# A change to a kernel

A Trainium2 kernel in Tile. Each change is traced through the code before it is run; then its result is given, and at the end why.

## The inputs

From the reference program:

~~~python
D_MODEL = 2048
BATCH = 1
SEQ = 512
DEPTH = 1
GRID_W = 64
CTX_LEN = 256
M_HEADS = 4
M_V = D_MODEL // 2
M_DV = M_V // M_HEADS
M_QK = M_V // 2
M_DQK = M_QK // M_HEADS
M_CHUNK = 64
R_W = D_MODEL // 2
R_N = 64
R_HEADS = R_W // R_N
R_LORA_W = 64
R_LORA_A = 64
R_LORA_G = 160
D_MIX = M_V + R_W
SPLIT_SIZES = (M_QK, M_QK, M_V, M_V, 4 * M_HEADS, R_W, R_W, R_W, 2 * R_LORA_W, 2 * R_LORA_A, R_LORA_G)
N_IN = 2 * M_QK + 2 * M_V + 4 * M_HEADS + 3 * R_W + 2 * R_LORA_W + 2 * R_LORA_A + R_LORA_G
D_FF = ((8 * D_MODEL // 3 + 255) // 256) * 256
NORM_EPS = 1e-6
GN_EPS = 64e-5
kernel_name = "hybrid_mlstm_rwkv7_prefix_dit_block"
_first_inputs = setup_inputs
_narrow_inputs = setup_inputs
~~~

The reference program's inputs, by name, type and shape:

~~~text
x: float32 [1, 512, 2048]
c: float32 [1, 2048]
ctx: float32 [1, 256, 2048]
c_ctx: float32 [2048]
w_mod: float32 [1, 2048, 12288]
b_mod: float32 [1, 12288]
g_norm1: float32 [1, 2048]
g_norm2: float32 [1, 2048]
w_in: float32 [1, 2048, 6576]
m_conv_w: float32 [1, 3, 1024]
m_conv_b: float32 [1, 1024]
m_gate_b: float32 [1, 4, 4]
m_norm_g: float32 [1, 1024]
r_w0: float32 [1, 2, 1024]
r_w_up: float32 [1, 2, 64, 1024]
r_a0: float32 [1, 2, 1024]
r_a_up: float32 [1, 2, 64, 1024]
r_g_up: float32 [1, 160, 1024]
r_k_k: float32 [1, 1024]
r_k_a: float32 [1, 1024]
r_r_k: float32 [1, 16, 64]
r_gn_w: float32 [1, 1024]
r_gn_b: float32 [1, 1024]
w_out: float32 [1, 2048, 2048]
f_w_up: float32 [1, 2048, 5632]
f_w_gate: float32 [1, 2048, 5632]
f_conv_w: float32 [1, 3, 3, 5632]
f_conv_b: float32 [1, 5632]
f_w_down: float32 [1, 5632, 2048]
g_final: float32 [2048]
~~~

## The kernel

This version passes the check below. Parts that the changes do not touch are left out, as marked.

~~~python
import math
import numpy as np
import concourse.bass as bass
import concourse.tile as tile
from concourse import mybir
F32 = mybir.dt.float32
F32R = mybir.dt.float32r
AF = mybir.ActivationFunctionType
ALU = mybir.AluOpType
PSUM = bass.MemoryType.PSUM
DRAM = bass.MemoryType.DRAM
P = 128
D = 2048
KT = D // P
NX = 512
NC_ = 256
GW = 64
GH = NX // GW
DFF = 5632
FT = DFF // P
GF = 4
NG = FT // GF
MH = 4
DV = 256
NPAIR = 8
CH = 64
EH = math.exp(-0.5)
QS = 128 ** -0.5
NEG = -1.0e30
OQ, OK, OV, OO, OG = 0, 512, 1024, 2048, 3072
OR, OKR, OVR = 3088, 4112, 5136
OLW, OLA, OLG = 6160, 6288, 6416
T_MISC, T_LW, T_LA, T_R, T_KR, T_Q, T_K, T_O, T_LG = 0, 1, 2, 3, 11, 19, 23, 27, 35
NCM = 36
_vn = [("bmod", 96), ("g1", 16), ("g2", 16), ("gf", 16), ("cw", 24), ("cb", 8), ("mng", 8), ("w0", 16),
       ("a0", 16), ("rkk", 8), ("rka", 8), ("rrk", 8), ("gnb", 8), ("gb", 1)]
VO = {}
_o = 0
for _n, _c in _vn:
    VO[_n] = _o
    _o += _c
NV = _o
GCOL = {}
for _h in range(MH):
    GCOL[_h] = _h
    GCOL[32 + _h] = 4 + _h
    GCOL[64 + _h] = 8 + _h
    GCOL[96 + _h] = 12 + _h
LGCOL = [c for c in range(P) if c not in GCOL][:32]
AHEAD = 3000
AHEAD_X = 3000
NEARLY = 2
WPARTS = 2
WRAW = 3
WBUF = 3
CTX_AT = (2, 4)
RX_AT = 2
MOD_PRIO = 0
GPB = 1
EVB = 3
GATES_AT = 0
LATE = (1,1,1,1,1,1,1,1)
LATE_H = (1,1,1,1)
HEAD_AT = (7, 7, 7, 7)
CHAIN_H = 0
FIN_H = 4
EARLY_AT = (2,3,3,3)
TCOPT = dict(schedule_with_timeline_sim=True)
class K:
    pass
def body(tc, A, dbg=None):
    nc = tc.nc
    pe, dve, act, pool, sp = nc.tensor, nc.vector, nc.scalar, nc.gpsimd, nc.sync
    dbg = dbg or {}
    cnt = [0]
    def nm(s):
        cnt[0] += 1
        return f"{s}_{cnt[0]}"
    class Pool:
        def __init__(self, name, **kw):
            self.cm = tc.tile_pool(name=name, bufs=1, reuse_waits="tile", **kw)
            self.p = self.cm.__enter__()
        def __call__(self, tag, shape, bufs=1, dt=F32):
            return self.p.tile(list(shape), dt, tag=tag, name=nm(tag), bufs=bufs)
        def close(self):
            self.cm.__exit__(None, None, None)
    dr_cm = tc.tile_pool(name="dr", bufs=1, space=DRAM)
    dr = dr_cm.__enter__()
    ps_cm = tc.tile_pool(name="ps", bufs=1, space=PSUM)
# ... lines 90 to 92 left out
    hp = Pool("hp")
    sm = Pool("sm")
    PB = {"acc": 2, "pre": 2, "ct": 1, "R": 3}
    def PS(tag, shape):
        return ps.tile(list(shape), F32, tag=tag, name=nm(tag), bufs=PB[tag])
    def DT(tag, shape, bufs=1):
        return dr.tile(list(shape), F32, tag=tag, name=nm(tag), bufs=bufs)
    def dump(name, ap):
        if name in dbg:
            sp.dma_start(dbg[name], ap)
    def cload(name, shape):
        t = cst("c_" + name, shape)
        sp.dma_start(t, A[name])
        return t
    rk = Pool("rk")
    rp = Pool("rp")
    cvec = rp("r_up", [P, KT, 2])
    sp.dma_start(cvec, A["cvec"])
    ones = cload("ones", [P, P])
# ... lines 112 to 125 left out
    def V(name, j=0, n=1):
        o = VO[name] + j
        return vecs[:, o:o + n]
    cpad = rp("r_kr", [P, KT, 32])
    pool.memset(cpad, 0.0)
    act.activation(cpad[:, :, 0:2], cvec, AF.Silu)
    csil = cst("csil", [P, KT])
    pool.tensor_copy(csil, cpad[:, :, 0])
    mod = cst("mod", [P, 96])
    modc = cst("modc", [P, 32])
    wm_tags = [("r_Gp", GPB), ("r_KR", 1), ("r_BK", 1), ("t_X", 1), ("t_Y", 1)]
    wm_i = [0]
    def ada_chunk(j):
        pt = PS("pre", [P, 512])
        def part(k, wm):
            c = k % 4
            pe.matmul(pt[32 * c:32 * c + 32, :], cpad[:, k, :], wm, start=k < 4, stop=k >= 12, tile_position=(0, 32 * c))
        for q in range(0, 8, 4):
            wm = hp("H", [P, 2, 2, 512], 8)
            sp.dma_start(wm, A["wmod"][j, q:q + 2].rearrange("q p g n -> p q g n"))
            for i in range(4):
                part(2 * q + i, wm[:, i // 2, i % 2, :])
            for i in range(2, 4):
                tg, nb = wm_tags[wm_i[0] % len(wm_tags)]
                wm_i[0] += 1
                wm = rp(tg, [P, 2, 512], nb)
                sp.dma_start(wm, A["wmod"][j, q + i])
                for g in range(2):
                    part(2 * (q + i) + g, wm[:, g, :])
        rs = sm("sq", [P, 512], 2)
        act.copy(rs, pt)
        pm = PS("R", [P, 4, 2])
        for i in range(4):
            pe.matmul(pm[:, i, :], rs[:, i * P:(i + 1) * P], selg, start=True, stop=True)
        for i, t in enumerate((mod, modc)):
            dve.tensor_tensor(t[:, 4 * j:4 * j + 4], pm[:, :, i], V("bmod", 4 * j, 4), ALU.add)
    late = []
    ahead_ = [AHEAD]
    def ada_late(j):
        while len(late) >= 2:
            ada_finish(*late.pop(0))
        acc = sm("adacc", [P, 512], 2)
        for k in range(KT):
            if k % 2 == 0:
                wm = am()
                sp.dma_start(wm, A["wmod"][j, k // 2])
            if k == 0:
                dve.tensor_scalar(acc, wm[:, 0], csil[:, k:k + 1], None, ALU.mult)
            else:
                dve.scalar_tensor_tensor(acc, wm[:, k % 2], csil[:, k:k + 1], acc, ALU.mult, ALU.add)
        late.append((j, acc))
    def ada_finish(j, acc):
        pm = PS("pre", [P, 4])
        for i in range(4):
            pe.matmul(pm[:, i:i + 1], acc[:, i * P:(i + 1) * P], ones[:, 0:1], start=True, stop=True)
        dve.tensor_tensor(mod[:, 4 * j:4 * j + 4], pm, V("bmod", 4 * j, 4), ALU.add)
    def ev():
        return sm("ev", [P, 512], EVB)
    def am():
        return sm("am", [P, 2, 512], 1)
    def rsqrt_big(dst, src, scale, eps_ap, n):
        t = ev()
        act.activation(dst, src, AF.Ln, bias=eps_ap, scale=scale)
        act.activation(dst, dst, AF.Exp, scale=-0.5)
        v = sm("sq", [P, 512], 2)
        dve.tensor_scalar(v[:, :n], src, scale, eps_ap, ALU.mult, ALU.add)
        dve.tensor_tensor(t[:, :n], dst, dst, ALU.mult)
        dve.scalar_tensor_tensor(t[:, :n], t[:, :n], -0.5, v[:, :n], ALU.mult, ALU.mult)
        dve.scalar_tensor_tensor(dst, t[:, :n], 1.5, dst, ALU.add, ALU.mult)
    def small_rsqrt(dst, src, scale, eps_ap, n, w):
        t = sm("srs" + w, [P, 8], 2)
        v = sm("srv" + w, [P, 8], 2)
        dve.tensor_scalar(v[:, :n], src, scale, eps_ap, ALU.mult, ALU.add)
        act.activation(t[:, :n], v[:, :n], AF.Ln)
        act.activation(dst, t[:, :n], AF.Exp, scale=-0.5)
        dve.tensor_tensor(t[:, :n], dst, dst, ALU.mult)
        dve.scalar_tensor_tensor(t[:, :n], t[:, :n], -0.5, v[:, :n], ALU.mult, ALU.mult)
        dve.scalar_tensor_tensor(dst, t[:, :n], 1.5, dst, ALU.add, ALU.mult)
    def rstd_of(r, load, n, acc=False):
        pt = PS("pre", [P, 512])
        if acc:
            su = ev()
            for k in range(KT):
                if k == 0:
                    act.activation(su[:, :n], load(k), AF.Square)
                    continue
                sq = sm("sq", [P, 512], 2)
                act.activation(sq[:, :n], load(k), AF.Square)
                dve.tensor_tensor(su[:, :n], su[:, :n], sq[:, :n], ALU.add)
            pe.matmul(pt[:, :n], ones, su[:, :n], start=True, stop=True)
        else:
            for k in range(KT):
                sq = sm("sq", [P, 512], 2)
                act.activation(sq[:, :n], load(k), AF.Square)
                pe.matmul(pt[:, :n], ones, sq[:, :n], start=k == 0, stop=k == KT - 1)
        rsqrt_big(r[:, :n], pt[:, :n], 1.0 / D, BN, n)
        return r
    def split_affine(t, sh, hi, lo):
        act.activation(hi, t, AF.Identity, bias=sh)
        dve.scalar_tensor_tensor(lo, t, sh, hi.bitcast(F32), ALU.add, ALU.subtract)
    def split(t, hi, lo):
        act.copy(hi, t)
        dve.tensor_tensor(lo, t, hi.bitcast(F32), ALU.subtract)
    class HT:
        def __init__(self, n):
            self.n = n
            self.per = 4 * 512 // n
            self.hi, self.lo = [], []
            for _ in range(KT // self.per):
                for l in (self.hi, self.lo):
                    l.append(hp("H", [P, 4, 512], 8, F32R))
        def _v(self, l, k):
            t = l[k // self.per].rearrange("p a b -> p (a b)")
            o = (k % self.per) * self.n
            return t[:, o:o + self.n]
        def h(self, k):
            return self._v(self.hi, k)
        def l(self, k):
            return self._v(self.lo, k)
    def modulated(src, rstd, gsc, sh, H, ks=range(KT)):
        for k in ks:
            t = sm("sq", [P, 512], 2)
            dve.scalar_tensor_tensor(t[:, :H.n], src(k), gsc[:, k:k + 1], rstd[:, :H.n], ALU.mult, ALU.mult)
            split_affine(t[:, :H.n], sh[:, k:k + 1], H.h(k), H.l(k))
    def wload(src, shape):
        n = shape[1] // WPARTS
        his, los = [], []
        with tc.high_priority(ahead_[0]):
            raw = wp("wraw", shape, WRAW)
            if not isinstance(src, list):
                src = [src]
            m = shape[1] // len(src)
            for i, a in enumerate(src):
                sp.dma_start(raw[:, i * m:i * m + m], a)
            for i in range(0, shape[1], n):
                sh = [P, n] + list(shape[2:])
                hi = wp("whi", sh, WBUF, F32R)
                lo = wp("wlo", sh, WBUF, F32R)
                split(raw[:, i:i + n], hi, lo)
                his.append(hi)
                los.append(lo)
        return (lambda i: his[i // n][:, i % n]), (lambda i: los[i // n][:, i % n])
    def proj(src, H, pt=None):
        n = H.n
        if pt is None:
            pt = PS("acc", [P, 512])
        for half in range(2):
            hi, lo = wload(src[half], [P, 8, P])
            for k8 in range(8):
                k = half * 8 + k8
                pe.matmul(pt[:, :n], hi(k8), H.h(k), start=k == 0, stop=False)
                pe.matmul(pt[:, :n], hi(k8), H.l(k), start=False, stop=False)
                pe.matmul(pt[:, :n], lo(k8), H.h(k), start=False, stop=k == KT - 1)
        return pt
    def proj2(srcs, H):
        pts = [PS("acc", [P, 512]) for _ in srcs]
        for half in range(2):
            ws = [wload(src[half], [P, 8, P]) for src in srcs]
            for k8 in range(8):
                k = half * 8 + k8
                for pt, (hi, lo) in zip(pts, ws):
                    pe.matmul(pt, hi(k8), H.h(k), start=k == 0, stop=False)
                    pe.matmul(pt, hi(k8), H.l(k), start=False, stop=False)
                    pe.matmul(pt, lo(k8), H.h(k), start=False, stop=k == KT - 1)
        return pts
    def proj_cm(t, H):
        return proj(A["wcm"][t], H)
    def proj_tm(t, H, evac):
        ntt = H.n // P
        pts = [PS("acc", [P, 512]) for _ in range(ntt // 2)]
        for q in range(4):
            hi, lo = wload(A["wtm"][t, q], [P, 4, 256])
            for k4 in range(4):
                k = q * 4 + k4
                for tt in range(ntt):
                    o = pts[tt // 2][:, (tt % 2) * 256:(tt % 2) * 256 + 256]
                    first = k == 0 and tt % 2 == 0
                    xs = slice(tt * P, tt * P + P)
                    pe.matmul(o, H.h(k)[:, xs], hi(k4), start=first, stop=False, skip_group_check=True)
                    pe.matmul(o, H.l(k)[:, xs], hi(k4), start=False, stop=False, skip_group_check=True)
                    pe.matmul(o, H.h(k)[:, xs], lo(k4), start=False, stop=k == KT - 1, skip_group_check=True)
        for tt in range(ntt):
            evac(tt, pts[tt // 2][:, (tt % 2) * 256:(tt % 2) * 256 + 256])
    kc_d = DT("kc_d", [MH, P, NC_])
    vc_d = DT("vc_d", [MH, 2, P, DV])
    qx_d = DT("qx_d", [MH, P, NX])
    kx_d = DT("kx_d", [MH, P, NX])
    vx_d = DT("vx_d", [MH, 4, P, DV])
    so_d = DT("so_d", [NPAIR, P, NX])
    kr_d = {"c": DT("kr_c", [NPAIR, P, NC_]), "x": DT("kr_x", [NPAIR, P, NX])}
# ... lines 316 to 318 left out
    mi_d = {"c": DT("mi_c", [P, NC_]), "x": DT("mi_x", [P, NX])}
    x1_d = DT("x1_d", [KT, P, NX])
    hmT = DT("hm_d", [NPAIR, P, NX])
    yT = DT("y_d", [NPAIR, P, NX])
    rows_d = DT("rows_d", [2, MH, 4, NX])
    mlast = cst("mlast", [64, 2])
    tokb = cst("tokb", [P, 14, 8])
    em = cst("em", [P, 4, 8])
    RW = {0: slice(0, 4), 1: slice(32, 36)}
    def conv1d(pt, j, n, dst):
        act.activation(dst, pt[:, :n], AF.Identity, bias=V("cb", j), scale=V("cw", 8 + j))
        dve.scalar_tensor_tensor(dst[:, 1:n], pt[:, 0:n - 1], V("cw", j), dst[:, 1:n], ALU.mult, ALU.add)
        dve.scalar_tensor_tensor(dst[:, 0:n - 1], pt[:, 1:n], V("cw", 16 + j), dst[:, 0:n - 1], ALU.mult, ALU.add)
    def scan(out, d0, d1, init, op0, op1):
        dve.tensor_tensor_scan(out, d0, d1, init, op0, op1)
    def hslot(*sizes):
        t = hp("H", [P, 2048], 8)
        o = 0
        for z in sizes:
            yield t[:, o:o + z]
            o += z
        assert o <= 2048
    def gates(seg, n):
        mi, T = (rk("r_y", [P, NX], 2) for _ in range(2))
        lf, b = (sm("adacc", [P, NX], 2)[0:64] for _ in range(2))
        t, mm = T[64:128], T[0:64]
        sp.dma_start(mi[:, :n], mi_d[seg])
# ... lines 346 to 348 left out
        act.activation(t[:, :n], t[:, :n], AF.Ln, bias=B1[64:128])
        dve.scalar_tensor_tensor(lf[:, :n], mi[64:128, :n], 0.0, t[:, :n], ALU.min, ALU.subtract)
        pool.memset(mm, 0.0)
        pool.memset(b, 0.0)
        return mi[0:64], lf, b, mm
    def after_key(d, dst, lf, mi):
        rev = slice(None) if d else slice(None, None, -1)
        scan(dst[:, rev], bconst[RW[d], 4:5].to_broadcast(list(dst.shape)), lf[:, rev], 0.0, ALU.add, ALU.add)
        dve.tensor_tensor(dst, dst, lf, ALU.subtract)
        dve.tensor_tensor(dst, dst, mi, ALU.add)
    def to_tok(cols, srcs):
        pt = PS("pre", [P, 8, 64])
        for j, s in enumerate(srcs):
            pe.transpose(pt[:, j, :], s, ident[0:64, 0:64])
        n = len(srcs)
        for d in range(2):
            act.copy(tokb[:, cols:cols + n, 4 * d:4 * d + 4], pt[:, 0:n, 32 * d:32 * d + 4])
    def gates_ctx():
        mi, lf, b3, mm = gates("c", NC_)
        for d in range(2):
            r = RW[d]
            rev = slice(None, None, -1) if d else slice(None)
            m = mm[r, 0:NC_]
            scan(m[:, rev], lf[r, 0:NC_][:, rev], mi[r, 0:NC_][:, rev], 0.0, ALU.add, ALU.max)
            e = NC_ - 1 if d == 0 else 0
            dve.tensor_copy(mlast[r, 0:1], m[:, e:e + 1])
            after_key(d, b3[r, 0:NC_], lf[r, 0:NC_], mi[r, 0:NC_])
        to_tok(0, [b3[:, 0:128], b3[:, 128:256]])
    def gates_x():
        mi, lf, b2, mm = gates("x", NX)
        for d in range(2):
            r = RW[d]
            rev = slice(None, None, -1) if d else slice(None)
            m = mm[r]
            scan(m[:, rev], lf[r][:, rev], mi[r][:, rev], mlast[r, 0:1], ALU.add, ALU.max)
            for j in range(4):
                bs = slice(128 * j, 128 * j + 128)
                ts_ = slice(128 * j, NX) if d == 0 else slice(0, 128 * j + 128)
                if j % 2 == 0:
                    cp = am()
                cj = cp[:, j % 2][r]
                o, a = cj[:, ts_], lf[r, ts_]
                n = o.shape[-1]
                scan(o[:, rev], bconst[r, 4:5].to_broadcast([4, n]), a[:, rev], 0.0, ALU.add, ALU.add)
                after_key(d, b2[r, bs], lf[r, bs], mi[r, bs])
                dve.tensor_tensor(mi[r, bs], mi[r, bs], cj[:, bs], ALU.subtract)
                dve.tensor_tensor(o, o, m[:, ts_], ALU.subtract)
                sp.dma_start(rows_d[d, :, j, ts_], o)
        to_tok(2, [q[:, 128 * j:128 * j + 128] for q in (mi, b2) for j in range(4)])
        to_tok(10, [mm[:, 128 * j:128 * j + 128] for j in range(4)])
        act.activation(em, tokb[:, 10:14, :], AF.Exp, scale=-1.0)
    def keep(pt, n, dst, fn=None):
        t = ev()
        if fn is None:
            act.copy(t[:, :n], pt[:, :n])
        else:
            act.activation(t[:, :n], pt[:, :n], fn)
        act.dma_start(dst, t[:, :n])
    def mlstm_v(h, H, dst):
        proj_tm(4 + h, H, lambda tt, s: keep(s, DV, dst[h, tt]))
    def mlstm_qk(i, H, dst):
        t = ev()
        conv1d(proj_cm(T_Q + i, H), i, H.n, t[:, :H.n])
        sp.dma_start(dst[i % 4], t[:, :H.n])
    def mlstm_head(h, early):
        if early:
            nps = "pre"
            qTx, mid = rp("r_kr", [P, NX]), rp("r_kk", [P, NX])
            kt = rp("r_KR", [P, 1024])
            kTx, t = kt[:, 0:NC_ + NX], kt[:, NC_ + NX:]
            hns = [rp("r_kd", [P, 2, DV], 2) for _ in range(2)]
            va, vc = rp("r_Gp", [P, 4, 257], GPB), rp("r_E1", [P, 2, 257])
            nmask = rp("r_up", [P, 2, P])
            bigs = [rp("r_BK", [P, 1024]), rp("t_X", [P, 1024])]
            Es = [rp(g, [P, NX]) for g in ("r_sg", "r_a", "r_cum", "r_t1")]
        else:
            nps = "acc"
            qk, mid, t = hslot(2 * NX + NC_, NX, DV)
            qTx, kTx = qk[:, 0:NX], qk[:, NX:]
            hn = qk[:, 0:4 * DV].rearrange("p (a v) -> p a v", v=DV)
# ... lines 429 to 431 left out
            nmask = nmask.rearrange("p (a v) -> p a v", v=P)
            bigs = list(hslot(1024, 1024))
            Es = list(hslot(NX, NX, NX, NX))
        hn = [a[:, i] for a in hns for i in range(2)]
        sp.dma_start(kTx[:, 0:NC_], kc_d[h])
# ... lines 437 to 441 left out
        for d in range(2):
            dh = 4 * d + h
            base = 0 if d == 0 else 3
            E = Es[2 * d]
# ... lines 446 to 451 left out
            for j in range(4):
                t0, t1 = (128 * j, NX) if d == 0 else (0, 128 * j + 128)
                ne = t1 - t0
                E = mid[:, 256 * d:256 * d + 256] if ne == 256 else big[:, pos[ne]:pos[ne] + ne]
                do = 128 * j - t0
                dg = E[:, do:do + 128]
                sp.dma_start(dg, rows_d[d, h, j:j + 1, 128 * j:128 * j + 128].to_broadcast([P, 128]))
                dve.scalar_tensor_tensor(dg, dg, tokb[:, 2 + j, dh:dh + 1], nmask[:, d, :], ALU.add, ALU.add)
                act.activation(dg, dg, AF.Exp)
                if t1 - t0 > 128:
                    jj, a0, a1 = (j + 1, 128 * j + 128, NX) if d == 0 else (j - 1, 0, 128 * j)
                    og = E[:, a0 - t0:a1 - t0]
                    sp.dma_start(og, rows_d[d, h, jj:jj + 1, a0:a1].to_broadcast([P, a1 - a0]))
                    act.activation(og, og, AF.Exp, bias=tokb[:, 6 + j, dh:dh + 1])
                Em[(d, 2 + j)] = (E, t0)
        sp.dma_start(qTx, qx_d[h])
        sp.dma_start(kTx[:, NC_:NC_ + NX], kx_d[h])
        sp.dma_start(va[:, :, 0:DV], vx_d[h].rearrange("a p v -> p a v"))
        if h == 0:
            dump("q0", qTx)
            dump("k0", kTx[:, NC_:])
        for j in range(6):
            pS = PS("pre", [P, 512])
            pe.matmul(pS, kTx[:, 128 * j:128 * j + 128], qTx, start=True, stop=True)
            for d in range(2):
                E, t0 = Em[(d, j)]
                n = E.shape[-1]
                dve.scalar_tensor_tensor(E, pS[:, t0:t0 + n], QS, E, ALU.mult, ALU.mult)
        ssq = sm("m_ssq", [P, 4], 2)
        for tt in range(4):
            nums = []
            dn = sm("m_dn", [P, 2], 2)
            for d in range(2):
                pn = PS(nps, [P, 257])
                use = [0, 1] + [2 + j for j in range(4) if (j <= tt if d == 0 else j >= tt)]
                for i, j in enumerate(use):
                    E, t0 = Em[(d, j)]
                    pe.matmul(pn, E[:, 128 * tt - t0:128 * tt - t0 + 128], (vc[:, j, :] if j < 2 else va[:, j - 2, :]), start=i == 0, stop=i == len(use) - 1)
                act.activation(dn[:, d:d + 1], pn[:, 256:257], AF.Abs)
                nums.append(pn)
            dve.tensor_tensor(dn, dn, em[:, tt, h::4], ALU.max)
            dve.reciprocal(dn, dn)
            act.activation(t, nums[0][:, 0:DV], AF.Copy, scale=dn[:, 0:1])
            dve.scalar_tensor_tensor(hn[tt], nums[1][:, 0:DV], dn[:, 1:2], t, ALU.mult, ALU.add)
            act.activation(t, hn[tt], AF.Square, accum_out=ssq[:, tt:tt + 1])
        rs = sm("m_rs", [P, 4], 2)
        small_rsqrt(rs, ssq, 1.0 / DV, BN, 4, "m")
        for tt in range(4):
            dve.tensor_scalar(hn[tt], hn[tt], rs[:, tt:tt + 1], None, ALU.mult)
        for half in range(2):
            so = rp("r_r", [P, NX]) if early else ev()
            sp.dma_start(so, so_d[2 * h + half])
            pt = PS(nps, [P, 512])
            for tt in range(4):
                pe.transpose(pt[:, 128 * tt:128 * tt + 128], hn[tt][:, 128 * half:128 * half + 128], ident)
            dve.scalar_tensor_tensor(so, pt, V("mng", 2 * h + half), so, ALU.mult, ALU.mult)
            sp.dma_start(hmT[2 * h + half], so)
            dump(f"hm{2 * h + half}", so)
    lw = {}
    la = {}
    Mst = DT("Mst", [NPAIR, 2, P, P])
    v_d = {"c": DT("v_c", [4, 2, P, 256]), "x": DT("v_x", [4, 4, P, 256])}
    class Unit:
        pass
    def vproj(p, H, seg):
        proj_tm(p, H, lambda tt, s: keep(s, 256, v_d[seg][p, tt]))
    def pair_shared(p, seg):
# ... lines 519 to 525 left out
        act.activation(sq[:, :n], s.kk[:, :n], AF.Square)
        pn = PS("pre", [P, 512])
        pe.matmul(pn[:, :n], bones, sq[:, :n], start=True, stop=True)
        act.activation(sq[:, :n], pn[:, :n], AF.Ln, bias=BK12)
        act.activation(sq[:, :n], sq[:, :n], AF.Exp, scale=-0.5)
# ... lines 531 to 537 left out
    def prep(p, s, seg, d=None):
# ... lines 539 to 544 left out
        v3 = lambda t: t.rearrange("p (c t) -> p c t", t=CH)
        both = lambda t: t[:, None, 0:n].to_broadcast([P, len(dirs), n])
        vd = lambda t: t.rearrange("p (d t) -> p d t", t=n)
        pw = PS("pre", [P, 512])
        pa = PS("pre", [P, 512])
        sg = rp("r_sg", [P, NX])
        a = rp("r_a", [P, NX])
        for j, (pt, t, vn) in enumerate(((pw, sg, "w0"), (pa, a, "a0"))):
            for i, d in enumerate(dirs):
                cs = slice(i * n, i * n + n)
                pe.matmul(pt[:, cs], s.up[:, j, d, :], (lw, la)[j][seg], start=True, stop=True)
            for i, d in enumerate(dirs):
                cs = slice(i * n, i * n + n)
# ... lines 558 to 560 left out
        KR = rp("r_KR", [P, 8, 128], 1)
        BK = rp("r_BK", [P, 8, 128], 1)
# ... lines 563 to 592 left out
        for hf in range(2):
            G = rp("r_Gp", [P, 4, 2, 128], GPB)
            gd = d if x else hf
            pgs = [PS("pre", [P, 4, 128]) for _ in range(2)]
            for c4 in range(4):
                for h, pg in enumerate(pgs):
# ... lines 599 to 624 left out
    def tsolve(units):
        half = sum(2 * u.nch for u in units)
        n = 2 * half
        X = rp("t_X", [P, 32, 32], 1)[0:n]
        Y = rp("t_Y", [P, 32, 32], 1)[0:n]
        so = DT("ts_o", [2, P, 32, 32], 4)
        off = [0, half]
        def blocks(u, b):
            bs = slice(32 * b, 32 * b + 32)
            q = u.p0 + b * u.q
            yield slice(q, q + u.q), u.G_d[bs, u.c0:u.c0 + u.nch, :, bs].rearrange("s c h t -> (c h) s t")
# ... lines 636 to 658 left out
    def chain_load(u, tt):
# ... lines 660 to 662 left out
        GK = rk("r_GK", [P, 2, 2, 256], 6)
# ... lines 664 to 675 left out
        XT = rk("t_XT", [64, 4, 32], 2)
# ... lines 677 to 688 left out
    def chain_init(u):
        u.M = rk(f"r_M{u.d}", [P, P], 4)
        if u.seg == "c":
            pool.memset(u.M, 0.0)
        else:
            sp.dma_start(u.M, Mst[u.p, u.d])
            u.y_d = DT("yr_d", [4, P, 128], 16)
    def chain_step(u, o, c, last):
# ... lines 697 to 699 left out
        UV = o.UV[:, ci, :]
# ... lines 701 to 746 left out
    def bonus(p, uf, ub, s):
        kd = uf.kd
        dve.tensor_tensor(kd, kd, ub.kd, ALU.add)
        dve.tensor_tensor(kd, kd, s.r, ALU.mult)
        rk2 = rk("r_rk2", [P, 2], 2)
        pool.tensor_scalar(rk2, bones2, V("rrk", p), None, ALU.mult)
        pb = PS("pre", [P, 4, 2])
        for tt in range(4):
            pe.matmul(pb[:, tt, :], kd[:, 128 * tt:128 * tt + 128], rk2, start=True, stop=True)
        bo = rk("r_bo", [P, 8], 6)
        act.copy(bo, pb.rearrange("p a b -> p (a b)"))
        return bo
# ... lines 759 to 772 left out
        rs = rk("r_rs", [P, 8], 1)
# ... lines 774 to 785 left out
        pt = PS("ct", [P, 512])
        for tt in range(4):
# ... lines 788 to 806 left out
        hi, lo = wload([A["wcm"][t, q // 2, :, ks] for t in ts], [P, 4 * n, P])
# ... lines 808 to 870 left out
    rc = rstd_of(rk("r_lw", [P, NX], 1), lambda k: ctxv[k // 8][:, k % 8, :], NC_)
    def xload(k, tag=None):
        t = sm(tag, [P, NX], 2) if tag else ev()
        sp.dma_start(t, A["xT"][:, k, :])
        return t
    xpair = [None]
    def xload2(k):
        if k < 8 or k % 4 < 2:
            return xload(k, "adacc")
        if k % 2 == 0:
            xpair[0] = am()
            sp.dma_start(xpair[0], A["xT"][:, k:k + 2, :])
        return xpair[0][:, k % 2]
# ... lines 884 to 886 left out
    for q in range(4):
# ... lines 888 to 897 left out
        if q == RX_AT:
            rx = rp("r_r", [P, NX])
            for k in range(KT):
# ... lines 901 to 905 left out
                dve.tensor_tensor(rx, rx, t, ALU.add)
            rpt = PS("pre", [P, 512])
            pe.matmul(rpt, ones, rx, start=True, stop=True)
            rsqrt_big(rx, rpt, 1.0 / D, BN, NX)
    Hx = HT(NX)
    modulated(xload2, rx, gsc[:, :, 0], mod[:, 0:16], Hx, range(8))
    solve_q, chain_q = [], []
    fin_q = []
    def fin_stream():
        while fin_q:
            p, us, bo = fin_q.pop(0)
            yield from finalize_pair(p, us[0], us[1], bo)
    fin = [None]
    def fin_step():
        if fin[0] is None:
            fin[0] = fin_stream()
        if next(fin[0], "end") == "end":
            fin[0] = None
    def do_finalize():
        while fin_q or fin[0] is not None:
            fin_step()
    def do_chain(n=1):
        if len(chain_q) >= n:
            job = [t for _ in range(n) for t in chain_q.pop(0)]
            chain([u for _, us, _ in job for u in us], fin_step)
            fin_q.extend(t for t in job if t[2] is not None)
    def do_solve(n=1):
        if len(solve_q) >= n:
            jobs = [solve_q.pop(0) for _ in range(n)]
            tsolve([u for job in jobs for _, us, _ in job for u in us])
            chain_q.extend(jobs)
    def ctx_job(p):
        do_chain()
        job = []
        for pp in range(p, p + 2):
            s = pair_shared(pp, "c")
            job.append((pp, prep(pp, s, "c"), None))
        do_solve()
        solve_q.append(job)
    def x_job(p):
        if p < 2:
# ... lines 947 to 954 left out
        if p == 0:
            do_solve()
        solve_q.append(job)
    for i, _ in enumerate(ctx_finish(Hc, part)):
        if i in CTX_AT:
            ctx_job(2 * CTX_AT.index(i))
    ahead_[0] = AHEAD_X
    with tc.high_priority(MOD_PRIO):
        modulated(xload2, rx, gsc[:, :, 0], mod[:, 0:16], Hx, range(8, 16))
    def x_first():
        for i, (pt, f) in enumerate(zip(proj2([A["wcm"][T_LW], A["wcm"][T_LA]], Hx), (AF.Tanh, None))):
            keep(pt, NX, l_d[i], f)
        pm = proj_cm(T_MISC, Hx)
        lh, ll = sm("am", [P, 2, 512], 1, F32R), [sm("adacc", [P, 512], 2, F32R) for _ in range(2)]
        def gate(pt, j):
            t = ev()
            act.activation(t, pt, AF.Sigmoid)
            split(t, lh[:, j], ll[j])
        gate(pm, 1)
        keep(pm, NX, mi_d["x"])
        gate(proj_cm(T_LG, Hx), 0)
        for q in range(0, NPAIR, 4):
            hi, lo = wload([A["rgup"][q + i] for i in range(4)], [P, 8, P])
            for i in range(4):
                pt = PS("acc", [P, 512])
                for j in range(2):
                    k = 2 * i + j
                    pe.matmul(pt, hi(k), lh[:, j], start=j == 0, stop=False)
                    pe.matmul(pt, hi(k), ll[j], start=False, stop=False)
                    pe.matmul(pt, lo(k), lh[:, j], start=False, stop=j == 1)
                keep(pt, NX, g_d[q + i])
    def x_pair(p):
        if p % 2 == 0:
            vproj(p // 2, Hx, "x")
        keep(proj_cm(T_KR + p, Hx), NX, kr_d["x"][p])
        keep(proj_cm(T_R + p, Hx), NX, r_d[p])
    def x_head(h):
        mlstm_qk(h, Hx, qx_d)
        mlstm_qk(4 + h, Hx, kx_d)
        mlstm_v(h, Hx, vx_d)
        for i in range(2 * h, 2 * h + 2):
            keep(proj_cm(T_O + i, Hx), NX, so_d[i], AF.Sigmoid)
    x_first()
    for p in range(2 * len(CTX_AT), NPAIR, 2):
        ctx_job(p)
    chunks = iter(range(8, 24))
    x_pair(0)
    for p in range(NPAIR):
        if p + 1 < NPAIR:
            x_pair(p + 1)
        if p == 0:
            for i, (t, q) in enumerate((("w", lw), ("a", la))):
                q["x"] = rk("r_l" + t, [P, NX], 1)
                sp.dma_start(q["x"], l_d[i])
        x_job(p)
        if p == GATES_AT:
            gates_ctx()
            gates_x()
        for _ in range(LATE[p]):
            ada_late(next(chunks))
        for h in range(MH):
            if HEAD_AT[h] == p and p < 7:
                x_head(h)
    do_solve(2)
    for h in range(MH):
        if h == CHAIN_H:
            do_chain(2)
        if HEAD_AT[h] == 7:
            x_head(h)
        for _ in range(LATE_H[h]):
            ada_late(next(chunks))
        if h == FIN_H - 1:
            do_finalize()
        for i in range(NEARLY):
            if EARLY_AT[i] == h:
                mlstm_head(i, True)
    for h in range(NEARLY, MH):
        mlstm_head(h, False)
    assert not chain_q and not solve_q
    for j in chunks:
        ada_late(j)
    while late:
        ada_finish(*late.pop(0))
    Hm = HT(NX)
    def mix(k):
        t = ev()
        sp.dma_start(t, hmT[k] if k < 8 else yT[k - 8])
        split(t, Hm.h(k), Hm.l(k))
    def out_half(m, half):
        pt = PS("acc", [P, 512])
        hi, lo = wload(A["wout"][m][half], [P, 8, P])
        for k8 in range(8):
            k = half * 8 + k8
            pe.matmul(pt, hi(k8), Hm.h(k), start=k8 == 0, stop=False)
            pe.matmul(pt, hi(k8), Hm.l(k), start=False, stop=False)
            pe.matmul(pt, lo(k8), Hm.h(k), start=False, stop=k8 == 7)
        return pt
    for k in range(8):
        mix(k)
    for m in range(KT):
        t = xload(m)
        pt = out_half(m, 0)
        dve.scalar_tensor_tensor(t, pt, mod[:, 32 + m:33 + m], t, ALU.mult, ALU.add)
        sp.dma_start(x1_d[m], t)
    ahead_[0] = AHEAD
    for k in range(8, 16):
        mix(k)
    rp.close()
    rk.close()
    gsc2 = cst("gsc2", [P, KT])
    dve.scalar_tensor_tensor(gsc2, mod[:, 64:80], 1.0, V("g2", 0, 16), ALU.add, ALU.mult)
    fp = Pool("fp")
    x1 = fp("x1", [P, KT, NX])
    for m in range(KT):
        sp.dma_start(x1[:, m, :], x1_d[m])
        pt = out_half(m, 1)
        dve.scalar_tensor_tensor(x1[:, m, :], pt, mod[:, 32 + m:33 + m], x1[:, m, :], ALU.mult, ALU.add)
    dump("x1", x1)
    r2 = rstd_of(ev(), lambda k: x1[:, k, :], NX, True)
    H2 = HT(NX)
    modulated(lambda k: x1[:, k, :], r2, gsc2, mod[:, 48:64], H2)
    fvec = fp("fvec", [P, FT, 10])
    sp.dma_start(fvec, A["fvec"])
    up = [fp(f"upad{i}", [P, GH + 2, GW + 2]) for i in range(2)]
    for t in up:
        pool.memset(t, 0.0)
    def ff_tile(f):
        u = up[f % 2]
        if f == 0:
            pu, pg = proj2([A["wup"][f], A["wgate"][f]], H2)
        else:
            pu = proj(A["wup"][f], H2)
        act.copy(u[:, 1:GH + 1, 1:GW + 1], pu.rearrange("p (a b) -> p a b", b=GW))
        if f:
            pg = proj(A["wgate"][f], H2)
        cv = fp("f_cv", [P, GH, GW], 2)
        dve.tensor_scalar(cv, u[:, 0:GH, 0:GW], fvec[:, f, 0:1], fvec[:, f, 9:10], ALU.mult, ALU.add)
        for tap in range(1, 9):
            a, b = divmod(tap, 3)
            dve.scalar_tensor_tensor(cv, u[:, a:a + GH, b:b + GW], fvec[:, f, tap:tap + 1], cv, ALU.mult, ALU.add)
        cf = cv.rearrange("p a b -> p (a b)")
        act.activation(cf, cf, AF.Gelu_apprx_tanh)
        dve.tensor_tensor(cf, pg, cf, ALU.mult)
        th = fp("fh", [P, NX], GF + 2, F32R)
        tl = fp("fl", [P, NX], GF + 2, F32R)
        split(cf, th, tl)
        return th, tl
    def final(su, cs, n):
        pt = PS("pre", [P, 512])
        pe.matmul(pt[:, 0:n], ones, su[:, 0:n], start=True, stop=True)
        r = sm("adacc", [P, 512], 2)
        rsqrt_big(r[:, 0:n], pt[:, 0:n], 1.0 / D, BN, n)
        for m in range(KT):
            t = fp("xt", [P, NX], 4)[:, 0:n]
            dve.scalar_tensor_tensor(t, x1[:, m, cs], V("gf", m), r[:, 0:n], ALU.mult, ALU.mult)
            sp.dma_start(A["out"][m][:, cs], t)
    ahead = 1
    ff = {f: ff_tile(f) for f in range(GF)}
    for g in range(NG):
        for f in range((g + 1) * GF, min((g + 1) * GF + ahead, FT)):
            ff[f] = ff_tile(f)
        for cs in (slice(0, NX),) if g < NG - 1 else (slice(0, NX // 2), slice(NX // 2, NX)):
            n = cs.stop - cs.start
            su = ev() if g == NG - 1 else None
            for m2 in range(0, KT, 2):
                hi, lo = wload(A["wdn"][g, m2 // 2], [P, 2, GF, P])
                for m in range(2):
                    pt = PS("acc", [P, 512])[:, 0:n]
                    for k in range(GF):
                        th, tl = ff[g * GF + k]
                        pe.matmul(pt, hi(m)[:, k, :], th[:, cs], start=k == 0, stop=False)
                        pe.matmul(pt, hi(m)[:, k, :], tl[:, cs], start=False, stop=False)
                        pe.matmul(pt, lo(m)[:, k, :], th[:, cs], start=False, stop=k == GF - 1)
                    xm = x1[:, m2 + m, cs]
                    dve.scalar_tensor_tensor(xm, pt, mod[:, 80 + m2 + m:81 + m2 + m], xm, ALU.mult, ALU.add)
                    if su is not None and m2 + m == 0:
                        act.activation(su[:, 0:n], xm, AF.Square)
                    elif su is not None:
                        sq = sm("sq", [P, 512], 2)
                        act.activation(sq[:, 0:n], xm, AF.Square)
                        dve.tensor_tensor(su[:, 0:n], su[:, 0:n], sq[:, 0:n], ALU.add)
            if su is not None:
                final(su, cs, n)
        for f in range((g + 1) * GF + ahead, min((g + 2) * GF, FT)):
            ff[f] = ff_tile(f)
    for q in (fp, sm, hp, wp, cst):
        q.close()
    ps_cm.__exit__(None, None, None)
    dr_cm.__exit__(None, None, None)
def pack(I):
    f = np.float32
    c_ = np.ascontiguousarray
    tr = lambda w: c_(w.T.reshape(KT, P, -1).transpose(1, 0, 2))
    ch = lambda v: v.reshape(-1, P).T
    o = {}
    o["xT"] = tr(I["x"][0])
    o["ctxT"] = tr(I["ctx"][0])
    o["cvec"] = c_(np.stack([I["c"][0], I["c_ctx"]]).reshape(2, KT, P).transpose(2, 1, 0))
    o["wmod"] = c_(I["w_mod"][0].reshape(8, 2, P, 24, 512).transpose(3, 0, 2, 1, 4))
    w = I["w_in"][0]
# ... lines 1155 to 1161 left out
    def tiles(w):
        return c_(w.reshape(2, 8, P, -1, P).transpose(3, 0, 2, 1, 4))
    o["wcm"] = tiles(cols)
    wt = np.concatenate([w[:, OVR:OVR + 1024], w[:, OV:OV + 1024]], axis=1)
    o["wtm"] = c_(wt.reshape(4, 4, P, 8, 256).transpose(3, 0, 2, 1, 4))
    o["wout"] = tiles(I["w_out"][0])
    o["wup"] = tiles(I["f_w_up"][0])
    o["wgate"] = tiles(I["f_w_gate"][0])
    o["wdn"] = c_(I["f_w_down"][0].reshape(NG, GF, P, KT // 2, 2, P).transpose(0, 3, 2, 4, 1, 5))
    v = np.zeros((P, NV), f)
    def put(n, a):
        v[:, VO[n]:VO[n] + a.shape[1]] = a
    put("bmod", ch(I["b_mod"][0]))
    put("g1", ch(I["g_norm1"][0]))
    put("g2", ch(I["g_norm2"][0]))
    put("gf", ch(I["g_final"]))
    put("cw", np.concatenate([ch(I["m_conv_w"][0, j]) for j in range(3)], axis=1))
# ... lines 1179 to 1196 left out
    o["rup"] = ru
    g2 = np.zeros((2, P, 1024), f)
    g2[0] = I["r_g_up"][0, :128]
    for i, c in enumerate(LGCOL):
        g2[1, c] = I["r_g_up"][0, 128 + i]
    o["rgup"] = c_(g2.reshape(2, P, NPAIR, P).transpose(2, 1, 0, 3))
    o["ones"] = np.ones((P, P), f)
    o["ident"] = np.eye(P, dtype=f)
# ... lines 1205 to 1219 left out
    rs = np.ones((P, NX + 1), f)
# ... lines 1221 to 1223 left out
def kernel(**inputs):
    import concourse.bacc as _bacc
    from concourse.bass_utils import run_bass_kernel_spmd as _run
    I = {k: np.asarray(v) for k, v in inputs.items()}
    arrays = {"in_" + k: v for k, v in pack(I).items()}
    nc = _bacc.Bacc("TRN2", target_bir_lowering=False, num_devices=1)
    A = {k[3:]: nc.dram_tensor(k, v.shape, mybir.dt.from_np(v.dtype), kind="ExternalInput").ap() for k, v in arrays.items()}
    A["out"] = nc.dram_tensor("out_0", (KT, P, NX), F32, kind="ExternalOutput").ap()
# ... lines 1232 to 1237 left out
~~~

## The check

Each version is built for the chip and then run in the instruction-level simulator with its race detector on. The run must end, and the outputs must be finite and agree with the reference within bounds. A version can fail by a data race, a semaphore race, a deadlock, NaN or inf, wrong values, a read of memory that it has not written, or a refusal by the build. The simulator fills memory that was never written with NaN and refuses most reads of bytes that still belong to an earlier tile. Tile gives a tile its slot at its first write; tiles of one tag take their slots in the order in which the code first writes them, while other ready work may be reordered; a deadlock over slots is found when the kernel is built. The race detector takes semaphore waits and drains, with what follows from them, as order. Queue order serves between TensorE's matmuls and transposes, except in the row-tile case below; on another engine it does not order a compute instruction's write after an earlier compute instruction's read, whatever the distance. It also counts as data races, when nothing orders them, two engines on one PSUM bank and 32-partition quadrant, reads included; two matmuls from different row tiles of one tiling mode into one bank and quadrant; and two Pool instructions in which different Q7 cores both read or both write the same 16 partitions, the cores being counted from each operand's start partition. A wait on an engine's compute instruction covers its earlier compute instructions. Most reads of SBUF or PSUM bytes last written under another tensor's name are refused, padding included.

## Change 1, to the kernel above

~~~diff
--- before.py
+++ after.py
@@ -1,3 +1,4 @@
+import contextlib
 import math
 import numpy as np
 import concourse.bass as bass
@@ -49,22 +50,23 @@
 LGCOL = [c for c in range(P) if c not in GCOL][:32]
 AHEAD = 3000
 AHEAD_X = 3000
-NEARLY = 2
+NEARLY = 3
 WPARTS = 2
 WRAW = 3
 WBUF = 3
 CTX_AT = (2, 4)
-RX_AT = 2
+RX_AT = 1
 MOD_PRIO = 0
 GPB = 1
 EVB = 3
 GATES_AT = 0
-LATE = (1,1,1,1,1,1,1,1)
-LATE_H = (1,1,1,1)
+PACE = (1,)
 HEAD_AT = (7, 7, 7, 7)
 CHAIN_H = 0
 FIN_H = 4
-EARLY_AT = (2,3,3,3)
+EARLY_AT = (1, 2, 4, 4)
+PRELOAD = True
+MIX = list(range(16))
 TCOPT = dict(schedule_with_timeline_sim=True)
 class K:
     pass
@@ -161,24 +163,33 @@
             dve.tensor_tensor(t[:, 4 * j:4 * j + 4], pm[:, :, i], V("bmod", 4 * j, 4), ALU.add)
     late = []
     ahead_ = [AHEAD]
-    def ada_late(j):
-        while len(late) >= 2:
-            ada_finish(*late.pop(0))
-        acc = sm("adacc", [P, 512], 2)
-        for k in range(KT):
-            if k % 2 == 0:
+    pace = [None, None]
+    def late_stream(chunks):
+        for j in chunks:
+            while len(late) >= 2:
+                ada_finish(*late.pop(0))
+            acc = sm("adacc", [P, 512], 2)
+            for k in range(0, KT, 2):
                 wm = am()
                 sp.dma_start(wm, A["wmod"][j, k // 2])
-            if k == 0:
-                dve.tensor_scalar(acc, wm[:, 0], csil[:, k:k + 1], None, ALU.mult)
-            else:
-                dve.scalar_tensor_tensor(acc, wm[:, k % 2], csil[:, k:k + 1], acc, ALU.mult, ALU.add)
-        late.append((j, acc))
+                yield
+                with tc.issue_after(pace[1]) if pace[1] is not None else contextlib.nullcontext():
+                    if k == 0:
+                        dve.tensor_scalar(acc, wm[:, 0], csil[:, k:k + 1], None, ALU.mult)
+                    else:
+                        dve.scalar_tensor_tensor(acc, wm[:, 0], csil[:, k:k + 1], acc, ALU.mult, ALU.add)
+                    dve.scalar_tensor_tensor(acc, wm[:, 1], csil[:, k + 1:k + 2], acc, ALU.mult, ALU.add)
+            late.append((j, acc))
+        while late:
+            ada_finish(*late.pop(0))
     def ada_finish(j, acc):
         pm = PS("pre", [P, 4])
         for i in range(4):
             pe.matmul(pm[:, i:i + 1], acc[:, i * P:(i + 1) * P], ones[:, 0:1], start=True, stop=True)
         dve.tensor_tensor(mod[:, 4 * j:4 * j + 4], pm, V("bmod", 4 * j, 4), ALU.add)
+    def ln_exp():
+        if PRELOAD:
+            tc.keep_in_program_order(act.preload_act_table_set("natural_log_exp_and_others"))
     def ev():
         return sm("ev", [P, 512], EVB)
     def am():
@@ -225,7 +236,7 @@
         dve.scalar_tensor_tensor(lo, t, sh, hi.bitcast(F32), ALU.add, ALU.subtract)
     def split(t, hi, lo):
         act.copy(hi, t)
-        dve.tensor_tensor(lo, t, hi.bitcast(F32), ALU.subtract)
+        return dve.tensor_tensor(lo, t, hi.bitcast(F32), ALU.subtract)
     class HT:
         def __init__(self, n):
             self.n = n
@@ -249,7 +260,7 @@
             split_affine(t[:, :H.n], sh[:, k:k + 1], H.h(k), H.l(k))
     def wload(src, shape):
         n = shape[1] // WPARTS
-        his, los = [], []
+        his, los, subs = [], [], []
         with tc.high_priority(ahead_[0]):
             raw = wp("wraw", shape, WRAW)
             if not isinstance(src, list):
@@ -261,9 +272,13 @@
                 sh = [P, n] + list(shape[2:])
                 hi = wp("whi", sh, WBUF, F32R)
                 lo = wp("wlo", sh, WBUF, F32R)
-                split(raw[:, i:i + n], hi, lo)
+                subs.append(split(raw[:, i:i + n], hi, lo).ins)
                 his.append(hi)
                 los.append(lo)
+        for i in PACE:
+            if pace[0] is not None:
+                pace[1] = subs[i]
+                next(pace[0], None)
         return (lambda i: his[i // n][:, i % n]), (lambda i: los[i // n][:, i % n])
     def proj(src, H, pt=None):
         n = H.n
@@ -410,6 +425,9 @@
         t = ev()
         conv1d(proj_cm(T_Q + i, H), i, H.n, t[:, :H.n])
         sp.dma_start(dst[i % 4], t[:, :H.n])
+    def run(gens):
+        while gens:
+            gens = [g for g in gens if next(g, "end") != "end"]
     def mlstm_head(h, early):
         if early:
             nps = "pre"
@@ -470,6 +488,7 @@
         if h == 0:
             dump("q0", qTx)
             dump("k0", kTx[:, NC_:])
+        yield
         for j in range(6):
             pS = PS("pre", [P, 512])
             pe.matmul(pS, kTx[:, 128 * j:128 * j + 128], qTx, start=True, stop=True)
@@ -477,10 +496,12 @@
                 E, t0 = Em[(d, j)]
                 n = E.shape[-1]
                 dve.scalar_tensor_tensor(E, pS[:, t0:t0 + n], QS, E, ALU.mult, ALU.mult)
-        ssq = sm("m_ssq", [P, 4], 2)
+        ssq = sm("m_ssq", [P, 4], 3)
         for tt in range(4):
+            if tt % 2 == 0:
+                yield
             nums = []
-            dn = sm("m_dn", [P, 2], 2)
+            dn = sm("m_dn", [P, 2], 4)
             for d in range(2):
                 pn = PS(nps, [P, 257])
                 use = [0, 1] + [2 + j for j in range(4) if (j <= tt if d == 0 else j >= tt)]
@@ -494,10 +515,12 @@
             act.activation(t, nums[0][:, 0:DV], AF.Copy, scale=dn[:, 0:1])
             dve.scalar_tensor_tensor(hn[tt], nums[1][:, 0:DV], dn[:, 1:2], t, ALU.mult, ALU.add)
             act.activation(t, hn[tt], AF.Square, accum_out=ssq[:, tt:tt + 1])
-        rs = sm("m_rs", [P, 4], 2)
+        yield
+        rs = sm("m_rs", [P, 4], 3)
         small_rsqrt(rs, ssq, 1.0 / DV, BN, 4, "m")
         for tt in range(4):
             dve.tensor_scalar(hn[tt], hn[tt], rs[:, tt:tt + 1], None, ALU.mult)
+        yield
         for half in range(2):
             so = rp("r_r", [P, NX]) if early else ev()
             sp.dma_start(so, so_d[2 * h + half])
@@ -997,7 +1020,6 @@
     x_first()
     for p in range(2 * len(CTX_AT), NPAIR, 2):
         ctx_job(p)
-    chunks = iter(range(8, 24))
     x_pair(0)
     for p in range(NPAIR):
         if p + 1 < NPAIR:
@@ -1010,8 +1032,7 @@
         if p == GATES_AT:
             gates_ctx()
             gates_x()
-        for _ in range(LATE[p]):
-            ada_late(next(chunks))
+            pace[0] = late_stream(range(8, 24))
         for h in range(MH):
             if HEAD_AT[h] == p and p < 7:
                 x_head(h)
@@ -1021,43 +1042,21 @@
             do_chain(2)
         if HEAD_AT[h] == 7:
             x_head(h)
-        for _ in range(LATE_H[h]):
-            ada_late(next(chunks))
         if h == FIN_H - 1:
             do_finalize()
         for i in range(NEARLY):
             if EARLY_AT[i] == h:
-                mlstm_head(i, True)
-    for h in range(NEARLY, MH):
-        mlstm_head(h, False)
+                run([mlstm_head(i, True)])
+    ln_exp()
+    run([mlstm_head(h, EARLY_AT[h] == 4 and h < NEARLY) for h in range(MH) if EARLY_AT[h] == 4 or h >= NEARLY])
     assert not chain_q and not solve_q
-    for j in chunks:
-        ada_late(j)
-    while late:
-        ada_finish(*late.pop(0))
     Hm = HT(NX)
     def mix(k):
         t = ev()
         sp.dma_start(t, hmT[k] if k < 8 else yT[k - 8])
         split(t, Hm.h(k), Hm.l(k))
-    def out_half(m, half):
-        pt = PS("acc", [P, 512])
-        hi, lo = wload(A["wout"][m][half], [P, 8, P])
-        for k8 in range(8):
-            k = half * 8 + k8
-            pe.matmul(pt, hi(k8), Hm.h(k), start=k8 == 0, stop=False)
-            pe.matmul(pt, hi(k8), Hm.l(k), start=False, stop=False)
-            pe.matmul(pt, lo(k8), Hm.h(k), start=False, stop=k8 == 7)
-        return pt
-    for k in range(8):
-        mix(k)
-    for m in range(KT):
-        t = xload(m)
-        pt = out_half(m, 0)
-        dve.scalar_tensor_tensor(t, pt, mod[:, 32 + m:33 + m], t, ALU.mult, ALU.add)
-        sp.dma_start(x1_d[m], t)
     ahead_[0] = AHEAD
-    for k in range(8, 16):
+    for k in MIX:
         mix(k)
     rp.close()
     rk.close()
@@ -1065,9 +1064,11 @@
     dve.scalar_tensor_tensor(gsc2, mod[:, 64:80], 1.0, V("g2", 0, 16), ALU.add, ALU.mult)
     fp = Pool("fp")
     x1 = fp("x1", [P, KT, NX])
+    sp.dma_start(x1[:, 0:2, :], A["xT"][:, 0:2, :])
     for m in range(KT):
-        sp.dma_start(x1[:, m, :], x1_d[m])
-        pt = out_half(m, 1)
+        if m % 2 == 0 and m + 2 < KT:
+            sp.dma_start(x1[:, m + 2:m + 4, :], A["xT"][:, m + 2:m + 4, :])
+        pt = proj(A["wout"][m], Hm)
         dve.scalar_tensor_tensor(x1[:, m, :], pt, mod[:, 32 + m:33 + m], x1[:, m, :], ALU.mult, ALU.add)
     dump("x1", x1)
     r2 = rstd_of(ev(), lambda k: x1[:, k, :], NX, True)
@@ -1108,11 +1109,16 @@
             t = fp("xt", [P, NX], 4)[:, 0:n]
             dve.scalar_tensor_tensor(t, x1[:, m, cs], V("gf", m), r[:, 0:n], ALU.mult, ALU.mult)
             sp.dma_start(A["out"][m][:, cs], t)
+    pace[1] = None
+    for _ in pace[0]:
+        pass
     ahead = 1
     ff = {f: ff_tile(f) for f in range(GF)}
     for g in range(NG):
         for f in range((g + 1) * GF, min((g + 1) * GF + ahead, FT)):
             ff[f] = ff_tile(f)
+        if g == NG - 1:
+            ln_exp()
         for cs in (slice(0, NX),) if g < NG - 1 else (slice(0, NX // 2), slice(NX // 2, NX)):
             n = cs.stop - cs.start
             su = ev() if g == NG - 1 else None
~~~

### Trace

1. The diff in order.
- Constants: `NEARLY = 3`, `RX_AT = 1`, `PACE = (1,)`, `EARLY_AT = (1, 2, 4, 4)`, `PRELOAD`, `MIX`; `LATE` and `LATE_H` go.
- `ada_late` becomes generator `late_stream`: tags `am` (1 slot), `adacc` (2), `pre` PSUM, writes `mod`.
- `ln_exp` preloads an activation table set.
- `split` returns its subtraction; `wload` keeps these in `subs` and advances the stream once per call.
- `mlstm_head` becomes a generator with yields; `m_ssq` 3 slots, `m_dn` 4, `m_rs` 3.
- The stream starts at `p == GATES_AT`, after `gates_x()`; the calls of `ada_late` and the block `for j in chunks: ada_late(j)` plus `while late:` go.
- Heads 2 and 3 run interleaved through `run`.
- `out_half` and the `x1_d` round trip go; `proj(A["wout"][m], Hm)` accumulates onto x loaded in `x1`.
- The stream is drained before `ff_tile` begins.

2. `RX_AT = 1`. `rx = rp("r_r", [P, NX])` is first written one pass earlier and read up to `modulated(..., range(8, 16))`. It already spanned `ctx_finish`. The surrounding lines of the quarter loop are left out, so what else changes there is not visible. No printed writer of `r_r` is newly placed inside its life.

3. Does the stream's single `am` slot lock? Per trip: `wm = am()`, `sp.dma_start(wm, ...)`, `yield`, then two DVE reads, then the next `am()`. The other printed users, `xload2`, `gates_x` and `x_first`, are all traced before `pace[0]` is set. The next tile's DMA waits for the two reads of the last one, so this closes.

4. `adacc`, 2 slots. Trip 1: acc0, `late` = [0]. Trip 2: acc1, `late` = [0, 1]. Trip 3: chunk 0 is finished first, then acc2 takes its slot. `final` takes `adacc` after the drain. At most two are live.

5. Can `issue_after(pace[1])` make a cycle? `pace[1]` is the DVE `tensor_tensor` of the second part, traced before the stream's reads. Every added edge points back in traced order, on one engine. The split itself waits for `whi`/`wlo` slots, freed by matmuls that do not read `acc` or `wm` of the stream. No cycle follows from the printed lines.

6. `ada_finish` inside `wload`: four single matmuls with `start=True` into a `pre` bank, between groups in `acc` banks. The Trainium skill's PSUM page says `first_mm` clears bits only within the bank and quadrants written, so the open `acc` groups survive. No `pre` tile is held across a printed `wload` call after the stream starts.

7. Arithmetic of the fused scale: k = 0 uses `wm[:, 0]` with column 0 of `csil`, then `wm[:, 1]` with column 1; k = 14 uses columns 14 and 15. All 16 are covered once.

8. When is each chunk written to `mod`? A chunk takes 8 yields (k = 0, 2, ..., 14). Let n be the chunk's index, j = 8 + n. Advance 1 starts n = 0. Advance 9 appends n = 0 and starts n = 1. Advance 17 appends n = 1, finds `len(late)` = 2 and calls `ada_finish` for n = 0. So chunk n reaches `mod` at advance 8n + 17:
- n = 3 (columns 44 to 47): advance 41.
- n = 7 (columns 60 to 63): advance 73.
- n = 8 (columns 64 to 67): advance 81.
- n = 9, 10, 11 (columns 68 to 79): advances 89, 97, 105.

9. How many advances before each read? `PACE = (1,)` gives one per `wload`. The stream starts in p = 0, after `x_pair(0)`, `x_pair(1)` and `x_job(0)`. An even `x_pair` makes 4 (`proj_tm`) + 2 + 2 = 8 calls, an odd one 4. `x_pair(2)` to `x_pair(7)` give 8 + 4 + 8 + 4 + 8 + 4 = 36. `x_head` makes 2 + 2 for q and k, 4 for v, 2 + 2 for the O tiles: 12. Four heads give 48. Together: 84. The printed parts of `mlstm_head`, `tsolve`, `bonus` and `mix` call no `wload`. Parts of `x_job`, `prep`, the chain functions and `finalize_pair` are left out; nothing printed there takes a projection weight. Reaching 105 would need 21 hidden calls.

10. Who reads `mod` at advance 84? The line `dve.scalar_tensor_tensor(gsc2, mod[:, 64:80], 1.0, V("g2", 0, 16), ALU.add, ALU.mult)` stands after `rk.close()` and before the `x1` loop. It reads columns 64 to 79. Columns 64 to 67 were written at advance 81. Columns 68 to 79 come at 89, 97 and 105, which fall inside the `x1` loop (16 `proj` calls, 32 advances, reaching 116). Tile's dependencies follow traced order, so those writes are later writes ordered behind the read, not producers for it.

11. Does some earlier write cover columns 68 to 79? `ada_chunk` also writes `mod` at `4 * j`, but chunks 8 to 23 are those handed to the stream, as they were to `ada_late`; the printed modulation before that uses `mod[:, 0:16]`. `mod` is in `cst`, closed only at the end, and no printed line clears it. The old version ran all of `chunks` and emptied `late` before this line, and that block was removed. The drain `for _ in pace[0]` comes only before `ff_tile`, which is too late for `gsc2` though in time for columns 80 to 95. The read therefore meets unwritten bytes, and the simulator's NaN fill would carry through `gsc2` into `modulated` and the output.

12. The other `mod` reads: columns 32 to 47 are complete at 41, before 84. Columns 48 to 63 are complete at 73. Both close.

13. Heads. `run` for heads 0 and 1 follows `x_head(0)` and `x_head(1)` at h = 1 and h = 2. Then head 2 (early, `rp` tags, numerators in `pre`) alternates with head 3 (`H` slots, numerators in `acc`). `nums` lives within one `tt`, and the yields stand before tt = 0 and tt = 2, so no numerator is held across one. `dn` also lives within a `tt`; `ssq` has 3 slots for two heads. The left-out head lines cannot be traced. Closed as far as printed.

14. Output projection: `sp.dma_start(x1[:, 0:2, :], A["xT"][:, 0:2, :])`, then pairs m + 2, m + 3 up to 14, 15. `xT` is [P, 16, 512], so shapes match. `proj` opens its group at k = 0 only and closes it at k = 15. The gate multiplies the whole sum, equal to the two former halves.

15. `ln_exp` writes no tensor. The Trainium skill's activation page places exp and ln in `natural_log_exp_and_others`, so the named set fits; the builder call itself is not shown.

16. Weighing. The early read of `mod[:, 68:80]` is fixed by traced order on every schedule: 84 advances against 105 needed. Nothing else reached a failure. The forecast is a read of never-written memory, whose symptom would be NaN.

Verdict before the run: it reads memory that it has not written, or goes out of bounds (chance of passing: 6 in 100).

### Result

The version read memory that it had not written, or went out of bounds.

~~~text
RuntimeError: Attempt to read data for sbuf tensor mod_15_111 (id: 20) accessed memory that's partially uninitialized
~~~

## Trying a fix

Steps 8 to 11 found this. The message's `mod_15_111` is the [P, 96] tile `mod`; "partially uninitialized" fits `mod[:, 64:80]` with only columns 64 to 67 written. The repair must supply advance 105 before this read. Moving the read past the `x1` loop keeps the stream's pace.

~~~diff
--- before.py
+++ after.py
@@ -1062,5 +1062,4 @@
     rk.close()
     gsc2 = cst("gsc2", [P, KT])
-    dve.scalar_tensor_tensor(gsc2, mod[:, 64:80], 1.0, V("g2", 0, 16), ALU.add, ALU.mult)
     fp = Pool("fp")
     x1 = fp("x1", [P, KT, NX])
@@ -1071,4 +1070,5 @@
         pt = proj(A["wout"][m], Hm)
         dve.scalar_tensor_tensor(x1[:, m, :], pt, mod[:, 32 + m:33 + m], x1[:, m, :], ALU.mult, ALU.add)
+    dve.scalar_tensor_tensor(gsc2, mod[:, 64:80], 1.0, V("g2", 0, 16), ALU.add, ALU.mult)
     dump("x1", x1)
     r2 = rstd_of(ev(), lambda k: x1[:, k, :], NX, True)
~~~

The 16 `proj` calls of the `x1` loop add 32 advances, from 84 to 116, so columns 64 to 79 are traced by advance 105, before the moved read. `modulated` still finds `gsc2` written, and columns 80 to 95 still come from the drain. No tile or slot is added; `gsc2` only takes its slot later. The remaining risk is a fault in the interleaved heads or the left-out lines that this read hid. Chance of passing: 85 in 100.

The patched version passed the check.

The run confirms that the moved read meets written columns; it was not run on a chip. One sentence of the try is false: not all of columns 80 to 95 come from the drain. By the printed counts chunk n = 12 (columns 80 to 83) is written at advance 113, inside the `x1` loop, and only columns 84 to 95 come from the drain. The patch cures the fault: `gsc2` is computed from the finished columns, and the stream keeps its pace. It gives up only the early start of `gsc2`, which nothing in the `x1` loop reads. Another place to mend is the drain, which could stand before the old `gsc2` line, at the cost of the stream's overlap with that loop.

## Why change 1 failed

The deciding rule, from the check, is that most reads of bytes never written are refused, the DVE read of `mod[:, 64:80]` here among them. That Tile leaves a later-traced write behind this read rests on its tracking of dependencies in traced order. Before the change, the `ada_late` calls set by `LATE` and `LATE_H`, the loop over the remaining `chunks` and the emptying of `late` all stood ahead of the `gsc2` line, and the calls and the loop protected it.

On a chip. A chip would be harmed too (not run): by the code, 12 of the 16 columns of `gsc2` would come from whatever SBUF held, which scales the second modulation wrongly.

The trace in hindsight. Steps 8 to 10 decided it, and their counts hold on a recount of the printed lines. Step 8's general "chunk n reaches `mod` at advance 8n + 17" is false for the last chunk, n = 15, which is finished at advance 129 together with n = 14; nothing turned on it. Step 16 is false in "whose symptom would be NaN": the simulator refused the read with a RuntimeError. Step 11 has the same slip in "the simulator's NaN fill would carry through `gsc2`"; no value was carried on. The result settles the doubt in step 9 about hidden `wload` calls in so far as `mod` was incomplete at a read. Steps 2 and 13 rested partly on left-out lines, as did step 11's account of which chunks `ada_chunk` writes, since its calls are not printed. The patched version, which keeps those parts, shows no fault there.

To carry over. When work that ran to completion before a consumer becomes a generator paced by other calls, count the advances made by each read of its output and compare them with the advance that writes the last column read; a final drain protects only the reads traced after it.
